# A change to a kernel

A Trainium2 kernel in Tile for eight cores. Each change is traced through the code before it is run; then its result is given, and at the end why.

## The inputs

From the reference program:

~~~python
D_MODEL = 2048
BATCH = 1
SEQ = 512
DEPTH = 1
D_MIX = D_MODEL
D_FOURIER = D_MIX // 2
N_FOURIER_GROUPS = 4
FOURIER_GROUP = D_FOURIER // N_FOURIER_GROUPS
D_MLSTM = D_MIX - D_FOURIER
N_MLSTM_HEADS = 4
HEAD_V = D_MLSTM // N_MLSTM_HEADS
HEAD_QK = HEAD_V // 2
D_QK = N_MLSTM_HEADS * HEAD_QK
N_GATES = 4 * N_MLSTM_HEADS
D_IN = D_FOURIER + 2 * D_QK + 2 * D_MLSTM + N_GATES
CHUNK = 64
D_FF = 5632
CONV_W = 3
N_MOD = 6
EPS = 1e-6
M_INIT = -1e30
kernel_name = "hybrid_fnet_mlstm_convffn_adaln_block"
_drawn_inputs = setup_float32
def setup_float32(seed: int = 0) -> dict:
    key = jax.random.key(0)
    ks = jax.random.split(key, 20)
    f32 = jnp.float32
    H = N_MLSTM_HEADS
    x = jax.random.normal(ks[0], (BATCH, SEQ, D_MODEL), f32)
    c = jax.random.normal(ks[1], (BATCH, D_MODEL), f32)
    w_ada = jax.random.normal(ks[2], (D_MODEL, N_MOD * D_MODEL), f32) * (0.5 * D_MODEL ** -0.5)
    b_ada = 0.02 * jax.random.normal(ks[3], (N_MOD * D_MODEL,), f32)
    norm1_w = 1.0 + 0.02 * jax.random.normal(ks[4], (D_MODEL,), f32)
    w_in = jax.random.normal(ks[5], (D_MODEL, D_IN), f32) * (D_MODEL ** -0.5)
    bi_f = -1.0 + 0.1 * jax.random.normal(ks[6], (H,), f32)
    bf_f = jnp.linspace(3.0, 6.0, H, dtype=f32) + 0.1 * jax.random.normal(ks[7], (H,), f32)
    bi_b = -1.0 + 0.1 * jax.random.normal(ks[8], (H,), f32)
    bf_b = jnp.linspace(3.0, 6.0, H, dtype=f32) + 0.1 * jax.random.normal(ks[9], (H,), f32)
    b_gates = jnp.concatenate([bi_f, bf_f, bi_b, bf_b])
    mlstm_norm_w = 1.0 + 0.02 * jax.random.normal(ks[10], (D_MLSTM,), f32)
    w_out = jax.random.normal(ks[11], (D_MIX, D_MODEL), f32) * (D_MIX ** -0.5)
    norm2_w = 1.0 + 0.02 * jax.random.normal(ks[12], (D_MODEL,), f32)
    w_up = jax.random.normal(ks[13], (D_MODEL, 2 * D_FF), f32) * (D_MODEL ** -0.5)
    w_conv = jax.random.normal(ks[14], (CONV_W, 2 * D_FF), f32) * (CONV_W ** -0.5)
    b_conv = 0.02 * jax.random.normal(ks[15], (2 * D_FF,), f32)
    w_down = jax.random.normal(ks[16], (D_FF, D_MODEL), f32) * (D_FF ** -0.5)
    norm_f_w = 1.0 + 0.02 * jax.random.normal(ks[17], (D_MODEL,), f32)
    return {"x": x, "c": c, "w_ada": w_ada, "b_ada": b_ada, "norm1_w": norm1_w,
            "w_in": w_in, "b_gates": b_gates, "mlstm_norm_w": mlstm_norm_w, "w_out": w_out,
            "norm2_w": norm2_w, "w_up": w_up, "w_conv": w_conv, "b_conv": b_conv,
            "w_down": w_down, "norm_f_w": norm_f_w}
def setup_float32(seed=0):
    import zlib
    import numpy as np
    out = dict(_drawn_inputs(seed))
    spreads = {}
    factors = {'norm1_w': 8.0, 'mlstm_norm_w': 27.951, 'norm2_w': 8.0, 'b_conv': 8.0, 'norm_f_w': 8.182}
    for name, (base, spread) in spreads.items():
        noise = np.random.default_rng([zlib.crc32(name.encode()), seed]).standard_normal(out[name].shape)
        drawn = base * np.exp(spread * noise) if base else spread * noise
        out[name] = __import__('jax').numpy.asarray(drawn.astype(out[name].dtype))
    for name, factor in factors.items():
        out[name] = (out[name] * factor).astype(out[name].dtype)
    return out
def setup_inputs():
    return {k: jnp.asarray(v).astype(jnp.bfloat16) for k, v in setup_float32(0).items()}
~~~

## The kernel

This version passes the check below. Parts that the changes do not touch are left out, as marked.

~~~python
import ml_dtypes
import numpy as np
import concourse.bass as bass
from concourse import mybir
BF = mybir.dt.bfloat16
F32 = mybir.dt.float32
ALU = mybir.AluOpType
ACT = mybir.ActivationFunctionType
GROUPS = [list(range(8))]
AXES = ("core_a", "core_b", "hbm")
EPS = 1e-6
P = 128
SEQ = 512
FF = 704
NCH = 11
def input_shard_spec():
    return {"w_out": (None, AXES), "w_down": (AXES, None)}
def _tables():
    t = np.arange(512)[:, None].astype(np.float64)
    s = np.arange(512)[None, :].astype(np.float64)
    ang = 2 * np.pi * ((t * s) % 512) / 512
    cs = np.concatenate([np.cos(ang)[:, 0:257], np.sin(ang)[:, 1:256]], axis=1)
# ... lines 23 to 38 left out
def kernel(tc, ins, outs):
# ... lines 40 to 44 left out
    def allgather(dst, src, pat):
        with tc.collective(replica_groups=GROUPS, shared_outs=[dst], sems=1) as cc:
            (recv,) = cc.sems
            inc = cc.remote_dma_broadcast_einops(dst, src, remote_sem=recv, repeat=pat)
            cc.wait_inc(recv, inc, acquire=[dst])
# ... lines 50 to 52 left out
    def load(out_, in_, depth=3, after=None):
# ... lines 54 to 57 left out
        if after is not None:
            tc.add_manual_dep(
# ... lines 60 to 64 left out
        if len(history) >= depth:
            tc.add_manual_dep(
# ... lines 67 to 70 left out
            )
        history.append(getattr(i, "ins", i))
        if small:
            o, s_ = small.pop(0)
            nc.sync.dma_start(out=o, in_=s_)
    def alltoall(dst, src, pat="R P S F -> S P R F"):
        with tc.collective(replica_groups=GROUPS, shared_outs=[dst], sems=1) as cc:
            (recv,) = cc.sems
            inc = cc.remote_dma_broadcast_einops(dst, src, remote_sem=recv, rearrange=pat)
            cc.wait_inc(recv, inc, acquire=[dst])
    ET = mybir.EngineType
    with (
        tc.manual_schedule(engines={ET.PE, ET.SP, ET.Pool, ET.Activation, ET.DVE}),
        tc.sbuf_pool(name="keep", bufs=1) as kp,
        tc.psum_pool(name="pacc", bufs=4) as pacc,
        tc.psum_pool(name="ptp", bufs=2) as ptp,
        tc.psum_pool(name="psm", bufs=2) as psm,
    ):
        pidv = nc.vector.partition_id()
        pidg = nc.gpsimd.partition_id()
        identb = kp.tile([P, 128], BF, name="identb")
        cst = kp.tile([P, 4, 512], BF, name="cst")
        cgsg = kp.tile([P, 2, 256], BF, name="cgsg")
        alt = kp.tile([P, 1], F32, name="alt")
        dp = tc.tile_pool(name="dram", bufs=1, space=bass.MemoryType.DRAM)
        dpool = dp.__enter__()
        wrev = dpool.tile([4, 127, 256], BF, name="wrev")
        ftab = kp.tile([P, 5, 128], F32, name="ftab")
        identf, tri_le, tri_ge = ftab[:, 0, :], ftab[:, 1, :], ftab[:, 2, :]
        ones_f = kp.tile([P, 128], F32, name="ones_f")
        ones_b = kp.tile([P, 128], BF, name="ones_b")
        eps_t = kp.tile([P, 1], F32, name="eps_t")
        nc.vector.memset(ones_f[:], 1.0)
        nc.vector.memset(ones_b[:], 1.0)
        nc.vector.memset(eps_t[:], EPS)
        eph = kp.tile([P, 1], F32, name="eph")
        nc.vector.memset(eph[:], 256 * EPS)
        rt1 = kp.tile([46, 128], BF, name="rt1")
        rt2 = kp.tile([64, 128], BF, name="rt2")
        vec1 = kp.tile([P, 46], F32, name="vec1")
        vec2 = kp.tile([P, 4, NCH], F32, name="vec2")
        bg = kp.tile([P, 16], BF, name="bg")
        nfw = kp.tile([P, 256], BF, name="nfw")
        mnw = kp.tile([P, 128], BF, name="mnw")
        modv = kp.tile([P, 12], F32, name="modv")
        sc = kp.tile([P, 16, 2], BF, name="sc")
        scf = kp.tile([P, 16], F32, name="scf")
        wout = kp.tile([P, 16, 256], BF, name="wout")
        wcs = kp.tile([P, 8, 2, 256], BF, name="wcs")
        wup = kp.tile([P, 16, 1472], BF, name="wup")
        xq = kp.tile([P, 2, 8, 260], F32, name="xq")
        xoT = kp.tile([P, 2, 512], BF, name="xoT")
        small.append((identb[:], d_bf[:, 0:128]))
        small.append((rt1[0:16, :], ins["c"].rearrange("o (k p) -> (o k) p", p=128)))
        small.append((rt1[28:44, :], ins["norm1_w"].rearrange("(k p) -> k p", p=128)))
        wsrc = ins["w_in"].rearrange("(k p) c -> p k c", p=128)
        with (
            tc.sbuf_pool(name="wada", bufs=2) as wap,
            tc.sbuf_pool(name="ph1", bufs=1) as p1,
        ):
            ada_tiles = {}
            ada_src = ins["w_ada"].rearrange("(k p) c -> p k c", p=128)
            def load_ada(i, n=4, tile_=None, after=None):
                t = wap.tile([P, 16, 256], BF, name="wada") if tile_ is None else tile_
                s = 16 // n
                for q in range(n):
                    load(
                        t[:, s * q : s * q + s, :],
                        ada_src[:, s * q : s * q + s, bass.ds(pid * 256 + i * 2048, 256)],
                        depth=5 if i == 0 else 3,
                        after=after if q == 0 else None,
                    )
                ada_tiles[i] = t
            def ada_add(i, ps):
                mo = modv[:, 2 * i : 2 * i + 2]
                nc.vector.tensor_add(mo, ps[:, :, 0], vec1[:, 16 + 2 * i : 18 + 2 * i])
                nc.vector.tensor_add(mo, mo, ps[:, :, 1])
            def ada_pieces(i):
                t = ada_tiles[i]
                ps = psm.tile([P, 2, 2], F32, name="sm")
                def gen():
                    for h in range(2):
                        for k in range(16):
                            nc.tensor.matmul(
                                ps[:, h, :], lhsT=t[:, k, h * 128 : h * 128 + 128], rhs=sc[:, k, :], start=(k == 0), stop=(k == 15)
                            )
                            yield
                return ps, gen()
            def calc_ada(i, add=True):
                t = ada_tiles[i]
                ps = psm.tile([P, 2, 2], F32, name="sm")
# ... lines 162 to 170 left out
                if add:
                    ada_add(i, ps)
                return ps
            wg = p1.tile([P, 16, 16], BF, name="wg")
            wqk = p1.tile([P, 16, 128], BF, name="wqk")
            wuvo = p1.tile([P, 16, 384], BF, name="wuvo")
            xT = p1.tile([P, 16, 512], BF, name="xT")
            pb = p1.tile([P, 4, 384], BF, name="pb")
# ... lines 179 to 181 left out
            for i in range(4):
                if i == 2:
                    pid = nc.sync.partition_id()
                    small.append(
                        (
                            rt1[16:28, :],
# ... lines 188 to 191 left out
                    )
                    small.append((rt1[44:46, :], ins["norm2_w"][bass.ds(pid * 256, 256)].rearrange("(h p) -> h p", p=128)))
                    small.append((bg[:], ins["b_gates"][:].unsqueeze(0).to_broadcast([P, 16])))
                    load_ada(0)
                    load_ada(1)
                xt = px.tile([P, 2048], BF, name=f"xt{i}")
                for q in range(2):
# ... lines 199 to 202 left out
                    )
                xts.append(xt)
            qbase = 1024 + (pid % 2) * 512 + (pid // 2) * 128
            for q in range(2):
                load(wqk[:, 8 * q : 8 * q + 8, :], wsrc[:, 8 * q : 8 * q + 8, bass.ds(qbase, 128)])
            load(wg[:], wsrc[:, :, 4096:4112])
            for q in range(2):
                for b, c0 in enumerate((0, 2048, 3072)):
                    load(
                        wuvo[:, 8 * q : 8 * q + 8, b * 128 : b * 128 + 128],
                        wsrc[:, 8 * q : 8 * q + 8, bass.ds(pid * 128 + c0, 128)],
                    )
                if q == 1:
                    load(ftab[:], d_f[:, :].rearrange("p (a c) -> p a c", a=5))
            load(cst[:], d_bf[:, 128 : 128 + 2048].rearrange("p (a c) -> p a c", a=4))
            small.append((mnw[:], ins["mlstm_norm_w"][bass.ds(pid * 128, 128)].unsqueeze(0).to_broadcast([P, 128])))
            small.append((nfw[:], ins["norm_f_w"][bass.ds(pid * 256, 256)].unsqueeze(0).to_broadcast([P, 256])))
            for q in range(4):
                src = ins["b_conv"] if q == 0 else ins["w_conv"][q - 1]
                r0 = q * NCH
                small.append((rt2[r0 : r0 + 5, :], src[bass.ds(pid * FF, 640)].rearrange("(m p) -> m p", p=128)))
                small.append((rt2[r0 + 5 : r0 + 6, 0:64], src[bass.ds(pid * FF + 640, 64)].unsqueeze(0)))
                small.append((rt2[r0 + 5 : r0 + 6, 64:128], src[bass.ds(pid * FF + 5632 + 640, 64)].unsqueeze(0)))
                small.append(
                    (rt2[r0 + 6 : r0 + 11, :], src[bass.ds(pid * FF + 5632, 640)].rearrange("(m p) -> m p", p=128))
                )
            wmi = p1.tile([P, 4, 256], BF, name="wmi")
            w128 = p1.tile([P, 4, 256], BF, name="w128")
            wmi = p1.tile([P, 4, 256], BF, name="wmi")
            w128 = p1.tile([P, 4, 256], BF, name="w128")
            wmi = p1.tile([P, 4, 256], BF, name="wmi")
            w128 = p1.tile([P, 4, 256], BF, name="w128")
            def load_wout():
                src = ins["w_out"].rearrange("(k p) c -> p k c", p=128)
                nc.sync.dma_start(
                    out=wrev[:], in_=ins["w_out"][0:1024, :].rearrange("(g f) c -> g f c", f=256)[:, 255:128:-1, :]
                )
                grp = ins["w_out"][0:1024, :].rearrange("(g f) c -> f g c", f=256)
                load(wout[:, 0:4, :], src[:, 0:8:2, :])
                load(wout[1:128, 4:8, :], wrev[:].rearrange("g p c -> p g c"))
                load(w128[:], grp[128:129, :, :].to_broadcast([P, 4, 256]))
                load(cgsg[:], d_bf[:, 2176 : 2176 + 1024].rearrange("p (a t c) -> p a t c", a=2, t=2)[:, :, 0, :])
                for q in range(2, 4):
                    load(wout[:, 4 * q : 4 * q + 4, :], src[:, 4 * q : 4 * q + 4, :])
            upsrc = ins["w_up"].rearrange("(k p) c -> p k c", p=128)
            def load_up(c0, c1, after=None, qs=range(4), vs=range(2)):
                for q in qs:
                    for v in vs:
                        load(
                            wup[:, 4 * q : 4 * q + 4, 768 * v + c0 : 768 * v + c1],
                            upsrc[:, 4 * q : 4 * q + 4, bass.ds(pid * FF + v * 5632 + c0, c1 - c0)],
                            after=after if q == qs[0] and v == vs[0] else None,
                        )
            junk = wcs[:, 0:4].rearrange("p a b c -> p (a b c)")
            rx = p1.tile([P, 4], F32, name="rx")
            g1 = p1.tile([P, 16], F32, name="g1")
            shl = p1.tile([P, 16, 2], BF, name="shl")
            wgf = p1.tile([P, 16, 16], F32, name="wgf")
            wg2 = p1.tile([P, 16, 32], BF, name="wg2")
            def x_tile(i):
                xt = xts[i]
                nc.scalar.activation(junk, xt[:], ACT.Square, accum_out=rx[:, i : i + 1])
                for hf in range(2):
                    tp = ptp.tile([P, 8, 128], BF, name="tp")
                    for k in range(8):
                        kk = hf * 8 + k
                        nc.tensor.transpose(tp[:, k, :], xt[:, kk * 128 : kk * 128 + 128], identb[:])
                    nc.vector.tensor_copy(xT[:, hf * 8 : hf * 8 + 8, i * 128 : i * 128 + 128], tp[:])
            def warm(n, src):
                t = pacc.tile([P, 512], F32, name="acc")
                for _ in range(n):
                    nc.tensor.matmul(t[:], lhsT=identb[:], rhs=src, start=True, stop=True)
            x_tile(0)
            x_tile(1)
            tps = ptp.tile([P, 64], BF, name="tp")
# ... lines 278 to 282 left out
            wrm = kp.tile([P, 1], F32, name="wrm")
            nc.scalar.activation(wrm[:], eps_t[:], ACT.Sqrt)
            calc_ada(0)
            calc_ada(1)
# ... lines 287 to 289 left out
            mg = kp.tile([P, 8, 4], F32, name="mg")
# ... lines 291 to 308 left out
            qkh = p1.tile([P, 16, 128], BF, name="qkh")
            qkl = p1.tile([P, 16, 128], BF, name="qkl")
            def split(k0, k1):
                for k in range(k0, k1):
                    nc.scalar.mul(qkh[:, k, :], wqk[:, k, :], g1[:, k : k + 1])
                    nc.vector.scalar_tensor_tensor(
                        out=qkl[:, k, :], in0=wqk[:, k, :], scalar=g1[:, k : k + 1], in1=qkh[:, k, :], op0=ALU.mult, op1=ALU.subtract
                    )
            split(0, 4)
            nc.scalar.activation(rx[:], rx[:], ACT.Sqrt, scale=1.0 / 2048, bias=eps_t[:])
            nc.vector.reciprocal(rx[:], rx[:])
            split(4, 8)
            nc.vector.tensor_tensor(
# ... lines 322 to 325 left out
            rxb = pm_.tile([P, 512], F32, name="mdg")
            split(8, 11)
            rxh = pm_.tile([P, 2, 4], F32, name="rxh")
            rxhb = pm_.tile([P, 4], BF, name="rxhb")
            rxd = pm_.tile([P, 2, 4, 128], BF, name="nmd", bufs=2)
# ... lines 331 to 340 left out
            sw = p1.tile([P, 4], F32, name="sw")
            gsh = p1.tile([P, 16], F32, name="gsh")
            gall = p1.tile([P, 4, 16], F32, name="gall")
            hdv = pidv // 2
            gsel = pm_.tile([P, 4, 4], F32, name="gsel")
            gI = [gsel[:, :, 0], gsel[:, :, 2]]
            fg = pm_.tile([P, 2, 4], F32, name="fg")
            ea = pm_.tile([P, 2, 4], F32, name="ea")
            def gates_shift():
                pgs = psm.tile([P, 16], F32, name="sm")
                for e in range(2):
                    for k in range(16):
                        nc.tensor.matmul(
                            pgs[:],
                            lhsT=shl[:, k, e : e + 1].to_broadcast([P, 128]),
                            rhs=wg[:, k, :],
                            start=(e == 0 and k == 0),
                            stop=(e == 1 and k == 15),
                        )
                nc.vector.tensor_tensor(out=gsh[:], in0=pgs[:], in1=bg[:], op=ALU.add)
            def gates_tile(pg, i):
                for k in range(16):
                    nc.tensor.matmul(
                        pg[:, i, :], lhsT=xT[:, k, i * 128 : i * 128 + 128], rhs=wg2[:, k, :], start=(k == 0), stop=(k == 15)
                    )
# ... lines 366 to 379 left out
            def shift_half(q):
                for m in range(3):
                    for k in range(8 * q, 8 * q + 8):
                        nc.tensor.matmul(
                            psw[:, q, m, :],
                            lhsT=wuvo[:, k, m * 128 : m * 128 + 128],
                            rhs=shl[:, k, :],
                            start=(k % 8 == 0),
                            stop=(k % 8 == 7),
                        )
            brow = p1.tile([P, 384], F32, name="brow")
            Fc = pm_.tile([P, 2, 4], F32, name="Fc")
            av = pm_.tile([P, 2, 4], F32, name="av")
            mrow = [pm_.tile([1, 512], BF, name=f"mrow{d}") for d in range(2)]
            emv = pm_.tile([P, 2, 4], F32, name="emv")
            Dm = [pm_.tile([P, 4, 512], BF, name=f"Dm{d}") for d in range(2)]
            zer = pm_.tile([P, 4], F32, name="zer")
            nc.gpsimd.memset(zer[:], 0.0)
            le = pm_.tile([P, 2, 2, 4], F32, name="le")
            lf = le[:, 0]
            ex = le[:, 1]
            lehl = pm_.tile([P, 2, 2, 2, 4], BF, name="lehl")
            tri_b = pm_.tile([P, 2, 128], BF, name="tri_b")
# ... lines 403 to 419 left out
            def forget_sums():
                pf = psm.tile([P, 2, 4], F32, name="sm")
# ... lines 422 to 433 left out
            arows = [pm_.tile([1, 512], F32, name=f"arow{d}") for d in range(2)]
            def scan_rows(d):
                pr = ptp.tile([1, 512], F32, name="tp")
                for i in range(4):
                    nc.tensor.transpose(pr[0:1, i * 128 : i * 128 + 128], av[:, d, i : i + 1], identf)
                nc.scalar.copy(arows[d][:], pr[:])
            def scan(d):
                arow = arows[d]
                rev = slice(None) if d == 0 else slice(None, None, -1)
                nc.vector.tensor_tensor_scan(
                    out=mrow[d][:, rev],
                    data0=arow[:, rev],
                    data1=arow[:, rev],
                    initial=-1e30,
                    op0=ALU.max,
                    op1=ALU.max,
                )
            def row_max(d):
                mb = ptp.tile([P, 512], F32, name="tp")
                nc.tensor.matmul(mb[:], lhsT=ones_b[0:1, :], rhs=mrow[d][:], start=True, stop=True)
                nmd = pm_.tile([P, 4, 128], F32, name="nmd", bufs=2)
# ... lines 455 to 462 left out
                for i in range(4):
                    lo, hi = ((i + 1) * 128, 512) if d == 0 else (0, i * 128)
                    if hi > lo:
                        nc.scalar.activation(Dm[d][:, i, lo:hi], mb[:, lo:hi], ACT.Exp, scale=-1.0, bias=av[:, d, i : i + 1])
                    nc.scalar.activation(
                        Dm[d][:, i, i * 128 : i * 128 + 128], nmd[:, i, :], ACT.Exp, bias=av[:, d, i : i + 1]
                    )
            def guard():
                pmc = psm.tile([P, 2, 4], F32, name="sm")
# ... lines 472 to 480 left out
                nc.vector.tensor_tensor(out=emv[:], in0=pmc[:], in1=Fc[:], op=ALU.add)
                nc.scalar.activation(emv[:], emv[:], ACT.Exp, scale=-1.0)
            def scale_v(k0, k1):
                for k in range(k0, k1):
                    nc.vector.tensor_scalar(
                        out=wuvo[:, k, :], in0=wuvo[:, k, :], scalar1=g1[:, k : k + 1], scalar2=None, op0=ALU.mult
                    )
            def scale_p(k0, k1):
                for k in range(k0, k1):
                    nc.gpsimd.tensor_scalar(
                        out=wuvo[:, k, :], in0=wuvo[:, k, :], scalar1=g1[:, k : k + 1], scalar2=None, op0=ALU.mult
                    )
            def scale_s(k0, k1):
                for k in range(k0, k1):
                    nc.scalar.mul(wuvo[:, k, :], wuvo[:, k, :], g1[:, k : k + 1])
            pq_ = pacc.tile([P, 512], F32, name="acc")
            for k in range(16):
                nc.tensor.matmul(pq_[:], lhsT=qkh[:, k, :], rhs=xT[:, k, :], start=(k == 0), stop=False)
                nc.tensor.matmul(pq_[:], lhsT=qkl[:, k, :], rhs=xT[:, k, :], start=False, stop=(k == 15))
                if k == 5:
                    gates_shift()
                    pg = psm.tile([P, 4, 32], F32, name="sm")
                if 6 <= k < 10:
                    gates_tile(pg, k - 6)
                if k == 9:
                    gates(pg)
                    nc.scalar.activation(ea[:], fg[:], ACT.Abs)
                    nc.scalar.activation(ea[:], ea[:], ACT.Exp, scale=-1.0)
                    nc.scalar.activation(ea[:], ea[:], ACT.Ln, bias=1.0)
                if k == 10:
                    psw = psm.tile([P, 2, 3, 2], F32, name="sm")
                    shift_half(0)
                    prx = ptp.tile([P, 512], F32, name="tp")
# ... lines 514 to 519 left out
                if k == 13:
                    psq = psm.tile([P, 2], F32, name="sm")
# ... lines 522 to 531 left out
            qf = p1.tile([P, 512], F32, name="qf")
            qhl = p1.tile([P, 2, 512], BF, name="qhl")
            for c0 in (0, 256):
                cs_ = slice(c0, c0 + 256)
                nc.vector.tensor_tensor(out=qf[:, cs_], in0=pq_[:, cs_], in1=rxb[:, cs_], op=ALU.mult)
                nc.scalar.activation(qhl[:, 0, cs_], qf[:, cs_], ACT.Identity, bias=sw[:, 0:1])
            scale_v(12, 14)
            scale_v(15, 16)
            sw2 = p1.tile([P, 2, 3], F32, name="sw2")
# ... lines 541 to 543 left out
            for m in range(3):
                dgb = p1.tile([P, 128], BF, name=f"dgb{m}")
                nc.vector.tensor_scalar(out=dgb[:], in0=identb[:], scalar1=sw[:, m + 1 : m + 2], scalar2=None, op0=ALU.mult)
                dgbs.append(dgb)
            forget_rows()
            for c0 in (0, 256):
# ... lines 550 to 555 left out
            scale_s(10, 12)
            nc.gpsimd.tensor_tensor(out=wmi[:], in0=wout[:, 0:4], in1=wout[:, 4:8], op=ALU.subtract)
            nc.gpsimd.tensor_tensor(out=wout[:, 0:4], in0=wout[:, 0:4], in1=wout[:, 4:8], op=ALU.add)
            nc.gpsimd.tensor_copy(alt[:], cgsg[:, 0, 128:129])
            nc.scalar.activation(wrm[:], eps_t[:], ACT.Exp)
            Pm = Dm
            qk = pm_.tile([P, 2, 2, 512], BF, name="qk")
            def unpack_qk():
                for e in (1, 0):
                    nc.vector.tensor_copy(
                        qk[:, e].rearrange("p b t -> p (b t)"),
                        qks.rearrange("p (g a) t -> p g a t", a=2)[:, bass.ds(hdv, 1), e, :].rearrange("p g t -> p (g t)"),
                    )
                load_ada(4, tile_=xq[:].rearrange("p n r f -> p (n r f)")[:, 0:2048].bitcast(BF).rearrange("p (k c) -> p k c", k=16))
                load_up(0, 256, qs=(0, 1))
                load_up(0, 256, qs=(2,), vs=(0,))
            for i in range(4):
                pa = pacc.tile([P, 384], F32, name="acc")
# ... lines 574 to 590 left out
                if i == 0:
                    forget_sums()
                    pbr = ptp.tile([P, 384], F32, name="tp")
# ... lines 594 to 596 left out
                nc.vector.scalar_tensor_tensor(
                    out=pb[:, i, :], in0=pa[:], scalar=rx[:, i : i + 1], in1=brow[:], op0=ALU.mult, op1=ALU.add
                )
                if i == 2:
                    for t in range(4):
                        st = pacc.tile([P, 512], F32, name="acc")
                        for n, (a, b) in enumerate(((0, 0), (0, 1), (1, 0))):
                            nc.tensor.matmul(
                                st[:], lhsT=qk[:, 1, a, t * 128 : t * 128 + 128], rhs=qk[:, 0, b, :], start=(n == 0), stop=(n == 2)
                            )
                        for d in range(2):
                            lo, hi = (t * 128, 512) if d == 0 else (0, (t + 1) * 128)
                            nc.vector.scalar_tensor_tensor(
                                out=Pm[d][:, t, lo:hi],
                                in0=st[:, lo:hi],
                                scalar=128.0**-0.5,
                                in1=Dm[d][:, t, lo:hi],
                                op0=ALU.mult,
                                op1=ALU.mult,
                            )
                    guard()
                    sgo = pm_.tile([P, 4, 128], F32, name="nmd", bufs=2)
                    nc.scalar.activation(sgo[:, 0:3], pb[:, 0:3, 256:384], ACT.Tanh, scale=0.5)
            nc.scalar.activation(sgo[:, 3], pb[:, 3, 256:384], ACT.Tanh, scale=0.5)
            folds = {}
            def fold(r, pool=ptp):
                g, hf = r // 2, r % 2
                pw = pool.tile([P, 2, 256], F32, name="tp" if pool is ptp else "acc")
                for a, w in enumerate((wout, wmi)):
                    nc.tensor.matmul(
                        pw[:, a, :], lhsT=cgsg[:, a, hf * 128 : hf * 128 + 128], rhs=w[:, g, :], start=True, stop=True
                    )
                folds[r] = pw
            def fold_out(r):
                nc.vector.scalar_tensor_tensor(
                    out=wcs[:, r, 0], in0=w128[:, r // 2, :], scalar=alt[:], in1=folds[r][:, 0], op0=ALU.mult, op1=ALU.add
                )
                nc.scalar.copy(wcs[:, r, 1], folds[r][:, 1])
            nc.gpsimd.tensor_scalar(out=sgo[:], in0=sgo[:], scalar1=8.0, scalar2=8.0, op0=ALU.mult, op1=ALU.add)
            nc.gpsimd.tensor_tensor(
                out=sgo[:], in0=sgo[:], in1=mnw[:].unsqueeze(1).to_broadcast([P, 4, 128]), op=ALU.mult
            )
            def pv_lists(j):
                return ((0, list(range(0, j + 1))), (1, list(range(j, 4))))
            pden = psm.tile([P, 2, 4], F32, name="sm")
            for j in range(4):
                for d, tl in pv_lists(j):
                    for n, i in enumerate(tl):
                        nc.tensor.matmul(
# ... lines 646 to 652 left out
            for j in range(4):
                pv = pacc.tile([P, 2, 128], F32, name="acc")
                for d, tl in pv_lists(j):
                    for n, i in enumerate(tl):
# ... lines 657 to 662 left out
                        )
                pvs.append(pv)
            pf_ = ptp.tile([P, 512], F32, name="tp")
            for t in range(4):
                nc.tensor.matmul(pf_[:], lhsT=pb[:, t, 0:128], rhs=cst[:, t, :], start=(t == 0), stop=(t == 3))
            dn = pm_.tile([P, 2, 4], F32, name="dn")
            nc.vector.scalar_tensor_tensor(out=dn[:], in0=pden[:], scalar=-1.0, in1=emv[:], op0=ALU.mult, op1=ALU.max)
            nc.vector.tensor_tensor(out=dn[:], in0=dn[:], in1=pden[:], op=ALU.max)
            nc.vector.reciprocal(dn[:], dn[:])
            hss = kp.tile([P, 4], F32, name="hss")
            hjk = pm_.tile([P, 128], BF, name="hjk")
            hfa = pm_.tile([P, 4, 128], F32, name="nmd", bufs=2)
            for j in range(4):
                nc.scalar.mul(hfa[:, j, :], pvs[j][:, 0, :], dn[:, 0, j : j + 1])
                nc.vector.scalar_tensor_tensor(
                    out=hfa[:, j, :], in0=pvs[j][:, 1, :], scalar=dn[:, 1, j : j + 1], in1=hfa[:, j, :], op0=ALU.mult, op1=ALU.add
                )
            for j in range(3):
                nc.scalar.activation(hjk[:], hfa[:, j, :], ACT.Square, accum_out=hss[:, j : j + 1])
            hjv = pm_.tile([P, 128], BF, name="hjv")
            nc.vector.scalar_tensor_tensor(
                out=hjv[:], in0=hfa[:, 3, :], scalar=1.0, in1=hfa[:, 3, :], op0=ALU.mult, op1=ALU.mult, accum_out=hss[:, 3:4]
            )
            fab = kp.tile([P, 512], BF, name="fab")
            fabs = kp.tile([P, 8, 512], BF, name="fabs")
            nc.scalar.copy(fab[:], pf_[:])
            nc.scalar.activation(wrm[:], eps_t[:], ACT.Sqrt)
            hsg = kp.tile([P, 8, 4], F32, name="hsg")
            hsb = kp.tile([P, 512], BF, name="hsb")
            hgs = kp.tile([P, 8, 512], BF, name="hgs")
            cc_cm = tc.collective(replica_groups=GROUPS, shared_outs=[hsg[:], fabs[:], hgs[:]], sems=3)
            cc = cc_cm.__enter__()
            def send(n, dst, src):
                inc = cc.remote_dma_broadcast_einops(dst, src, remote_sem=cc.sems[n], repeat="R p f -> S p R f")
                cc.wait_inc(cc.sems[n], inc, acquire=[dst])
            send(0, hsg[:], hss[:])
            send(1, fabs[:], fab[:])
            for r in range(5):
                fold(r, pacc if r else ptp)
            for r in range(3):
                nc.vector.scalar_tensor_tensor(
                    out=wcs[:, r, 0], in0=w128[:, r // 2, :], scalar=alt[:], in1=folds[r][:, 0], op0=ALU.mult, op1=ALU.add
                )
            ps2 = calc_ada(2, add=False)
            hr = kp.tile([P, 4], F32, name="hr")
            hgv = hsg[:].rearrange("p (g e) i -> p g e i", e=2)
            nc.vector.tensor_copy(hr[:], hgv[:, bass.ds(hdv, 1), 0, :].rearrange("p g i -> p (g i)"))
            nc.vector.tensor_tensor(
                out=hr[:], in0=hr[:], in1=hgv[:, bass.ds(hdv, 1), 1, :].rearrange("p g i -> p (g i)"), op=ALU.add
            )
            nc.scalar.activation(hr[:], hr[:], ACT.Sqrt, bias=eph[:])
            ada_add(2, ps2)
            nc.vector.reciprocal(hr[:], hr[:])
            for r in range(3):
                nc.scalar.copy(wcs[:, r, 1], folds[r][:, 1])
            ps4, pieces = ada_pieces(4)
            for _ in range(20):
                next(pieces, None)
            tph = psm.tile([P, 512], BF, name="sm")
            for j in range(4):
                hg = pm_.tile([P, 128], BF, name="hg", bufs=4)
                nc.vector.scalar_tensor_tensor(
                    out=hg[:], in0=hfa[:, j, :], scalar=hr[:, j : j + 1], in1=sgo[:, j, :], op0=ALU.mult, op1=ALU.mult
                )
                nc.tensor.transpose(tph[:, j * 128 : j * 128 + 128], hg[:], identb[:])
                for _ in range(4):
                    next(pieces, None)
            ci = nc.vector.tensor_copy(hsb[:], tph[:])
            load_ada(3, after=getattr(ci, "ins", ci))
            load_up(0, 256, qs=(2,), vs=(1,))
            load_up(0, 256, qs=(3,))
            send(2, hgs[:], hsb[:])
            cc_cm.__exit__(None, None, None)
            fold(5)
            fold(6, pacc)
            fold(7, pacc)
            for r in range(3, 8):
                fold_out(r)
            g2 = kp.tile([P, 2], F32, name="g2")
            gg = kp.tile([P, 2], F32, name="gg")
            def gains(ps4):
                ada_add(4, ps4)
                nc.vector.scalar_tensor_tensor(
                    out=g2[:], in0=modv[:, 8:10], scalar=1.0, in1=vec1[:, 44:46], op0=ALU.add, op1=ALU.mult
                )
                nc.vector.tensor_tensor(out=gg[:], in0=g2[:], in1=modv[:, 4:6], op=ALU.mult)
            pm_cm.__exit__(None, None, None)
        with tc.sbuf_pool(name="ph2", bufs=1, reuse_waits="tile") as p2:
            wdn = p2.tile([P, 6, 2048], BF, name="wdn")
            x1T = p2.tile([P, 2, 512], BF, name="x1T")
            pw_cm = tc.sbuf_pool(name="pw", bufs=1)
            pw = pw_cm.__enter__()
            yp = []
            yg = []
            def up_w(k, m):
                if m < 5:
                    return wup[:, k, m * 128 : m * 128 + 128]
                if m > 5:
                    return wup[:, k, 768 + (m - 6) * 128 : 768 + (m - 5) * 128]
                return wup[:, k, 640:768]
            tps = ptp.tile([P, 64], BF, name="tp")
            nc.tensor.transpose(tps[:, 0:44], rt2[0:44, :], identb[0:44, 0:44])
            nc.vector.tensor_copy(vec2[:], tps[:, 0:44].rearrange("p (a m) -> p a m", a=4))
            ssq = p2.tile([P, 4], F32, name="ssq")
            ssg = p2.tile([P, 8, 4], F32, name="ssg")
# ... lines 768 to 773 left out
            for n in range(2):
                pay = pw.tile([P, 520], BF, name=f"pay{n}")
                nc.gpsimd.memset(pay[:, 512:520], 0.0)
                pays.append(pay)
            pus = {}
            up_last = [None]
            def up_part(m, n, t, rs=range(8)):
                if (m, t) not in pus:
                    pus[m, t] = pacc.tile([P, 512], F32, name="acc")
                w = 256 + t
                for r in rs:
                    up_last[0] = nc.tensor.matmul(
                        pus[m, t][:, 0:w],
                        lhsT=up_w(2 * r + n, m),
                        rhs=xgs[n][:, r, 256 * t : 256 * t + w],
                        start=(n == 0 and r == 0),
                        stop=(n == 1 and r == 7),
                    )
            def fourier(n):
                ns = slice(n * 128, n * 128 + 128)
                pE = pacc.tile([P, 512], F32, name="acc")
                pO = pacc.tile([P, 512], F32, name="acc")
                for r in range(8):
                    nc.tensor.matmul(pE[:, 0:257], lhsT=wcs[:, r, 0, ns], rhs=fabs[:, r, 0:257], start=(r == 0), stop=(r == 7))
                for r in range(8):
                    nc.tensor.matmul(pO[:, 0:255], lhsT=wcs[:, r, 1, ns], rhs=fabs[:, r, 257:512], start=(r == 0), stop=(r == 7))
                ev = pw.tile([P, 257], F32, name=f"ev{n}")
                nc.scalar.copy(ev[:], pE[:, 0:257])
                y = pw.tile([P, 512], F32, name=f"y{n}")
                nc.vector.tensor_tensor(out=y[:, 1:256], in0=ev[:, 1:256], in1=pO[:, 0:255], op=ALU.subtract)
                nc.vector.tensor_tensor(out=y[:, 511:256:-1], in0=ev[:, 1:256], in1=pO[:, 0:255], op=ALU.add)
                nc.scalar.copy(y[:, 0:257:256], ev[:, 0:257:256])
                nc.vector.scalar_tensor_tensor(
                    out=y[:], in0=y[:], scalar=modv[:, 4 + n : 5 + n], in1=xoT[:, n, :], op0=ALU.mult, op1=ALU.add
                )
                if n == 0:
                    gains(ps4)
                z_ = pw.tile([P, 512], F32, name=f"yg{n}")
                nc.scalar.mul(z_[:], y[:], g2[:, n : n + 1])
                yp.append(y)
                yg.append(z_)
            fourier(0)
            fourier(1)
            with tc.collective(replica_groups=GROUPS, shared_outs=[xgs[0], xgs[1], ssg[:]], sems=4) as cc:
                def send(n, dst, src):
                    inc = cc.remote_dma_broadcast_einops(dst, src, remote_sem=cc.sems[n], repeat="R p f -> S p R f")
                    cc.wait_inc(cc.sems[n], inc, acquire=[dst])
                for n in range(2):
                    ns = slice(n * 128, n * 128 + 128)
                    pm1 = pacc.tile([P, 512], F32, name="acc")
                    for r in range(8):
                        nc.tensor.matmul(pm1[:], lhsT=wout[:, 8 + r, ns], rhs=hgs[:, r, :], start=(r == 0), stop=(r == 7))
                    if n == 0:
                        ps3 = calc_ada(3, add=False)
                    for c0, c1 in ((0, 256), (256, 512)) if n == 0 else ((0, 512),):
                        if n == 0 and c0 == 256:
                            ada_add(3, ps3)
                            for h in range(2):
                                nc.gpsimd.tensor_copy(pays[h][:, 512:513], modv[:, 6 + h : 7 + h])
                        nc.vector.scalar_tensor_tensor(
                            out=pays[n][:, c0:c1], in0=pm1[:, c0:c1], scalar=gg[:, n : n + 1], in1=yg[n][:, c0:c1], op0=ALU.mult, op1=ALU.add
                        )
                        c2 = 520 if c1 == 512 else c1
                        send(2 if n else c0 // 256, xgs[n][:, :, c0:c2], pays[n][:, c0:c2])
                    nc.vector.scalar_tensor_tensor(
                        out=x1T[:, n, :], in0=pm1[:], scalar=modv[:, 4 + n : 5 + n], in1=yp[n][:], op0=ALU.mult, op1=ALU.add
                    )
                    sq = pw.tile([P, 512], BF, name=f"sq{n}")
                    sqs.append(sq)
                    nc.scalar.activation(sq[:], x1T[:, n, :], ACT.Square)
                warm(1, fabs[:, 0, :])
                for m in (0, 6):
                    up_part(m, 0, 0)
                pss = psm.tile([P, 4], F32, name="sm")
                for i in range(4):
                    for n in range(2):
                        nc.tensor.matmul(
                            pss[:, i : i + 1], lhsT=sqs[n][:, i * 128 : i * 128 + 128], rhs=ones_b[:, 0:1], start=(n == 0), stop=(n == 1)
                        )
                nc.vector.tensor_copy(ssq[:], pss[:])
                send(3, ssg[:], ssq[:])
            pw_cm.__exit__(None, None, None)
            pt_cm = tc.sbuf_pool(name="pt", bufs=1, reuse_waits="tile")
            pt = pt_cm.__enter__()
            act = pt.tile([P, 6, 512], BF, name="act")
            nc.gpsimd.memset(act[0:64, 5, :], 0.0)
            cb = p2.tile([P, NCH], F32, name="cb")
            z = p2.tile([P, NCH, 514], BF, name="z")
            for m in (0, 6):
                up_part(m, 0, 1)
            load_up(256, 512, after=getattr(up_last[0], "ins", up_last[0]))
            def load_down(after):
                nc.gpsimd.memset(wdn[0:64, 5, :], 0.0)
                for k in range(5):
                    for q in range(2):
                        load(
                            wdn[:, k, q * 1024 : q * 1024 + 1024],
                            ins["w_down"][k * 128 : k * 128 + 128, q * 1024 : q * 1024 + 1024],
                            after=after if k == 0 and q == 0 else None,
                        )
                load(wdn[64:128, 5, :], ins["w_down"][640:704, :])
            r2 = p2.tile([P, 4], F32, name="r2")
            nc.vector.reduce_sum(r2[:], ssg[:].rearrange("p r i -> p i r"), axis=mybir.AxisListType.X)
            nc.scalar.activation(r2[:], r2[:], ACT.Sqrt, scale=1.0 / 2048, bias=eps_t[:])
            nc.vector.reciprocal(r2[:], r2[:])
            dg2 = p2.tile([P, 2, 4, 128], BF, name="dg2")
            for i in range(4):
# ... lines 881 to 886 left out
            r2b = p2.tile([P, 512], F32, name="r2b")
# ... lines 888 to 900 left out
            def conv(m):
                t1 = pt.tile([P, 512], F32, name="t1", bufs=2)
                nc.scalar.activation(
                    t1[:], z[:, m, 1:513], ACT.Identity, scale=vec2[:, 2, m : m + 1], bias=cb[:, m : m + 1]
                )
                nc.vector.scalar_tensor_tensor(
                    out=t1[:], in0=z[:, m, 0:512], scalar=vec2[:, 1, m : m + 1], in1=t1[:], op0=ALU.mult, op1=ALU.add
                )
                u = pt.tile([P, 512], BF, name="u", bufs=2)
# ... lines 910 to 914 left out
            def finish_tile(m):
                u = conv(m)
                if m < 5:
                    sil[m] = pt.tile([P, 512], BF, name="sa", bufs=2)
                    nc.scalar.activation(sil[m][:], u[:], ACT.Silu)
                elif m == 5:
                    s5 = pt.tile([P, 512], BF, name="sa", bufs=2)
                    nc.scalar.activation(s5[64:128, :], u[0:64, :], ACT.Silu)
                    nc.vector.tensor_tensor(out=act[64:128, 5, :], in0=s5[64:128, :], in1=u[64:128, :], op=ALU.mult)
                else:
                    nc.vector.tensor_tensor(out=act[:, m - 6, :], in0=sil[m - 6][:], in1=u[:], op=ALU.mult)
# ... lines 926 to 928 left out
            prb = ptp.tile([P, 512], F32, name="tp")
# ... lines 930 to 937 left out
            for q in range(2):
                t = pt.tile([P, 8, 256], BF, name="stg", bufs=2)
                for e in range(2):
# ... lines 941 to 943 left out
                    )
                halves.append(t)
            load_down(None)
            g2b = p2.tile([P, 256], BF, name="g2b")
# ... lines 948 to 950 left out
            acc5 = p2.tile([P, 256], F32, name="acc5")
            a5hl = p2.tile([P, 2, 256], BF, name="a5hl")
            def gate2_part(k0, k1):
                for k in range(k0, k1):
                    w5 = halves[k // 8][:, k % 8, :]
                    if k == 0:
                        nc.vector.tensor_scalar(out=acc5[:], in0=w5, scalar1=scf[:, 0:1], scalar2=None, op0=ALU.mult)
                    else:
                        nc.vector.scalar_tensor_tensor(
                            out=acc5[:], in0=w5, scalar=scf[:, k : k + 1], in1=acc5[:], op0=ALU.mult, op1=ALU.add
                        )
                if k1 == 16:
                    nc.vector.tensor_copy(a5hl[:, 0], acc5[:])
                    nc.vector.tensor_tensor(out=a5hl[:, 1], in0=acc5[:], in1=a5hl[:, 0], op=ALU.subtract)
            unpack(0, r2b)
            x1t = p2.tile([P, 4, 256], BF, name="x1t")
            for n in range(2):
                tp = ptp.tile([P, 512], BF, name="tp")
                for i in range(4):
                    nc.tensor.transpose(tp[:, i * 128 : i * 128 + 128], x1T[:, n, i * 128 : i * 128 + 128], identb[:])
                nc.scalar.copy(x1t[:, :, n * 128 : n * 128 + 128], tp[:].rearrange("p (i c) -> p i c", i=4))
            g2r = p2.tile([P, 256], F32, name="g2r")
            pgr = None
            def gate2_row():
                for e in range(2):
                    nc.tensor.matmul(pgr[:], lhsT=ones_b[:], rhs=a5hl[:, e], start=(e == 0), stop=(e == 1))
                nc.vector.tensor_tensor(out=g2r[:], in0=pgr[:], in1=g2b[:], op=ALU.add)
# ... lines 978 to 1001 left out
            frs = [pt.tile([P, 8, 129], F32, name=f"fr{i}") for i in range(4)]
# ... lines 1003 to 1006 left out
            def down_mm(i, pd, c, ks, first_, last_):
                for n, k in enumerate(ks):
                    nc.tensor.matmul(
                        pd[:],
                        lhsT=act[:, k, i * 128 : i * 128 + 128],
                        rhs=wdn[:, k, c * 512 : c * 512 + 512],
                        start=(first_ and n == 0),
                        stop=(last_ and n == len(ks) - 1),
                    )
            def down_evac(i, pd, c):
                dst = stgs[i][:, 2 * c : 2 * c + 2, :].rearrange("p s c -> p (s c)")
                if i == 0 and c % 2 == 1:
                    nc.vector.tensor_copy(dst, pd[:])
                else:
                    evac_last[0] = nc.scalar.copy(dst, pd[:])
            def exchange(i):
                inc = cc.remote_dma_broadcast_einops(rsts[i], stgs[i][:], remote_sem=cc.sems[i], rearrange="R P S F -> S P R F")
                cc.wait_inc(cc.sems[i], inc, acquire=[rsts[i]])
                return rsts[i]
            red_sum = {}
            evac_last = [None]
            def reduce_sum(i, rst):
                if i == 3:
                    pq = []
                    for h in range(2):
                        ph = psm.tile([P, 128], F32, name="sm")
                        for r in range(8):
                            nc.tensor.matmul(
                                ph[:], lhsT=identb[:], rhs=rst[:, r, h * 128 : h * 128 + 128], start=(r == 0), stop=(r == 7)
                            )
                        pq.append(ph[:])
                else:
                    ta = pt.tile([P, 512], F32, name="t1", bufs=2)
                    tb = pt.tile([P, 512], F32, name="t1", bufs=2)
                    for o, r0 in ((ta, 0), (tb, 4)):
                        nc.vector.tensor_tensor(
                            out=o[:].rearrange("p (r c) -> p r c", r=2), in0=rst[:, r0 : r0 + 2], in1=rst[:, r0 + 2 : r0 + 4], op=ALU.add
                        )
                    nc.vector.tensor_tensor(out=ta[:], in0=ta[:], in1=tb[:], op=ALU.add)
                    pq = tb[:, 0:256]
                    nc.vector.tensor_tensor(out=pq, in0=ta[:, 0:256], in1=ta[:, 256:512], op=ALU.add)
                red_sum[i] = pq if i == 3 else [pq]
            def reduce(i):
                pq = red_sum[i]
                x2 = pt.tile([P, 256], F32, name="x2", bufs=2)
                w = 256 // len(pq)
                for n, part in enumerate(pq):
                    hs = slice(n * w, n * w + w)
                    nc.vector.tensor_tensor(out=x2[:, hs], in0=part, in1=g2r[:, hs], op=ALU.mult)
                    nc.vector.tensor_tensor(out=x2[:, hs], in0=x2[:, hs], in1=x1t[:, i, hs], op=ALU.add)
                fp = pt.tile([P, 129], F32, name="fp", bufs=2)
                jk = pt.tile([P, 256], BF, name="jk")
                nc.scalar.activation(jk[:], x2[:], ACT.Square, accum_out=fp[:, 128:129])
                nc.vector.tensor_tensor(out=fp[:, 0:128].bitcast(BF), in0=x2[:], in1=nfw[:], op=ALU.mult)
                return fp
            def gather(i, fp):
                inc = cc.remote_dma_broadcast_einops(frs[i][:], fp[:], remote_sem=cc.sems[4 + i], repeat="R p f -> S p R f")
                cc.wait_inc(cc.sems[4 + i], inc, acquire=[frs[i][:]])
                return frs[i]
            def emit(i, fr):
                rr = pt.tile([P, 1], F32, name="rr", bufs=2)
                nc.vector.reduce_sum(
                    rr[:], fr[:, :, 128:129].rearrange("p r o -> p (r o)"), axis=mybir.AxisListType.X
                )
                nc.scalar.activation(rr[:], rr[:], ACT.Sqrt, scale=1.0 / 2048, bias=eps_t[:])
                nc.vector.reciprocal(rr[:], rr[:])
                ot = pt.tile([P, 8, 256], BF, name="ot", bufs=2)
                if i == 3:
                    nc.scalar.mul(ot[:, 6:8], fr[:, 6:8, 0:128].bitcast(BF), rr[:])
                    for r0 in (0, 3):
                        nc.vector.tensor_scalar(
                            out=ot[:, r0 : r0 + 3], in0=fr[:, r0 : r0 + 3, 0:128].bitcast(BF), scalar1=rr[:], scalar2=None, op0=ALU.mult
                        )
                        nc.sync.dma_start(
                            out=out[0, i * 128 : i * 128 + 128, r0 * 256 : r0 * 256 + 768],
                            in_=ot[:, r0 : r0 + 3].rearrange("p r c -> p (r c)"),
                        )
                    nc.scalar.dma_start(
                        out=out[0, i * 128 : i * 128 + 128, 1536:2048], in_=ot[:, 6:8].rearrange("p r c -> p (r c)")
                    )
                else:
                    nc.vector.tensor_scalar(out=ot[:], in0=fr[:, :, 0:128].bitcast(BF), scalar1=rr[:], scalar2=None, op0=ALU.mult)
                    nc.sync.dma_start(out=out[0, i * 128 : i * 128 + 128, :], in_=ot[:].rearrange("p r c -> p (r c)"))
            early = (0, 1, 2, 3, 5)
            rst = fr = None
            for i in range(4):
                stgs[i] = pt.tile([P, 8, 256], BF, name="stg", bufs=2)
                if i == 0:
                    pds = [pacc.tile([P, 512], F32, name="acc") for c in range(4)]
                    for c in range(4):
# ... lines 1097 to 1101 left out
                else:
                    for c in range(4):
                        pd = pacc.tile([P, 512], F32, name="acc")
# ... lines 1105 to 1110 left out
                        if c == 3 and i == 1:
                            pgr = psm.tile([P, 256], F32, name="sm")
# ... lines 1113 to 1116 left out
                if i == 0:
                    nc.scalar.activation(wrm[:], eps_t[:], ACT.Sqrt)
                if i == 2:
                    fr = gather(1, reduce(1))
# ... lines 1121 to 1135 left out
~~~

## The check

Each version is built for the chip and then run in the instruction-level simulator with its race detector on. The run must end, and the outputs must be finite and agree with the reference within bounds. A version can fail by a data race, a semaphore race, a deadlock, NaN or inf, wrong values, a read of memory that it has not written, or a refusal by the build. The simulator fills memory that was never written with NaN and refuses most reads of bytes that still belong to an earlier tile. Tile gives a tile its slot at its first write; tiles of one tag take their slots in the order in which the code first writes them, while other ready work may be reordered; a deadlock over slots is found when the kernel is built.

## Change 1, to the kernel above

~~~diff
--- before.py
+++ after.py
@@ -228,10 +228,6 @@
                 )
             wmi = p1.tile([P, 4, 256], BF, name="wmi")
             w128 = p1.tile([P, 4, 256], BF, name="w128")
-            wmi = p1.tile([P, 4, 256], BF, name="wmi")
-            w128 = p1.tile([P, 4, 256], BF, name="w128")
-            wmi = p1.tile([P, 4, 256], BF, name="wmi")
-            w128 = p1.tile([P, 4, 256], BF, name="w128")
             def load_wout():
                 src = ins["w_out"].rearrange("(k p) c -> p k c", p=128)
                 nc.sync.dma_start(
@@ -618,6 +614,7 @@
                     sgo = pm_.tile([P, 4, 128], F32, name="nmd", bufs=2)
                     nc.scalar.activation(sgo[:, 0:3], pb[:, 0:3, 256:384], ACT.Tanh, scale=0.5)
             nc.scalar.activation(sgo[:, 3], pb[:, 3, 256:384], ACT.Tanh, scale=0.5)
+            nc.scalar.activation(wrm[:], eps_t[:], ACT.Sqrt)
             folds = {}
             def fold(r, pool=ptp):
                 g, hf = r // 2, r % 2
@@ -686,7 +683,6 @@
             fab = kp.tile([P, 512], BF, name="fab")
             fabs = kp.tile([P, 8, 512], BF, name="fabs")
             nc.scalar.copy(fab[:], pf_[:])
-            nc.scalar.activation(wrm[:], eps_t[:], ACT.Sqrt)
             hsg = kp.tile([P, 8, 4], F32, name="hsg")
             hsb = kp.tile([P, 512], BF, name="hsb")
             hgs = kp.tile([P, 8, 512], BF, name="hgs")
@@ -711,14 +707,13 @@
                 out=hr[:], in0=hr[:], in1=hgv[:, bass.ds(hdv, 1), 1, :].rearrange("p g i -> p (g i)"), op=ALU.add
             )
             nc.scalar.activation(hr[:], hr[:], ACT.Sqrt, bias=eph[:])
-            ada_add(2, ps2)
             nc.vector.reciprocal(hr[:], hr[:])
             for r in range(3):
                 nc.scalar.copy(wcs[:, r, 1], folds[r][:, 1])
             ps4, pieces = ada_pieces(4)
             for _ in range(20):
                 next(pieces, None)
-            tph = psm.tile([P, 512], BF, name="sm")
+            tph = ptp.tile([P, 512], BF, name="tp")
             for j in range(4):
                 hg = pm_.tile([P, 128], BF, name="hg", bufs=4)
                 nc.vector.scalar_tensor_tensor(
@@ -728,6 +723,7 @@
                 for _ in range(4):
                     next(pieces, None)
             ci = nc.vector.tensor_copy(hsb[:], tph[:])
+            ada_add(2, ps2)
             load_ada(3, after=getattr(ci, "ins", ci))
             load_up(0, 256, qs=(2,), vs=(1,))
             load_up(0, 256, qs=(3,))
@@ -803,6 +799,9 @@
                 nc.vector.tensor_tensor(out=y[:, 1:256], in0=ev[:, 1:256], in1=pO[:, 0:255], op=ALU.subtract)
                 nc.vector.tensor_tensor(out=y[:, 511:256:-1], in0=ev[:, 1:256], in1=pO[:, 0:255], op=ALU.add)
                 nc.scalar.copy(y[:, 0:257:256], ev[:, 0:257:256])
+                yp.append(y)
+            def fourier_gain(n):
+                y = yp[n]
                 nc.vector.scalar_tensor_tensor(
                     out=y[:], in0=y[:], scalar=modv[:, 4 + n : 5 + n], in1=xoT[:, n, :], op0=ALU.mult, op1=ALU.add
                 )
@@ -810,9 +809,9 @@
                     gains(ps4)
                 z_ = pw.tile([P, 512], F32, name=f"yg{n}")
                 nc.scalar.mul(z_[:], y[:], g2[:, n : n + 1])
-                yp.append(y)
                 yg.append(z_)
             fourier(0)
+            fourier_gain(0)
             fourier(1)
             with tc.collective(replica_groups=GROUPS, shared_outs=[xgs[0], xgs[1], ssg[:]], sems=4) as cc:
                 def send(n, dst, src):
@@ -835,6 +834,8 @@
                         )
                         c2 = 520 if c1 == 512 else c1
                         send(2 if n else c0 // 256, xgs[n][:, :, c0:c2], pays[n][:, c0:c2])
+                    if n == 0:
+                        fourier_gain(1)
                     nc.vector.scalar_tensor_tensor(
                         out=x1T[:, n, :], in0=pm1[:], scalar=modv[:, 4 + n : 5 + n], in1=yp[n][:], op0=ALU.mult, op1=ALU.add
                     )
~~~

### Trace

1. Hunks in order.
 - Four repeated `wmi`/`w128` `tile()` lines in p1 (bufs=1) go.
 - A Sqrt on `wrm` moves from after the `fab` copy to after the last Tanh (ACT).
 - `ada_add(2, ps2)` (DVE; `modv[:, 4:6]`, tag "sm") moves from before the `hr` reciprocal to after `ci`.
 - `tph` moves from psm/"sm" to ptp/"tp".
 - `fourier` splits; its gain part becomes `fourier_gain(n)`, with n=0 where it was and n=1 inside the collective that sends `pays`.

2. Tiles `wmi`, `w128`. Did any instruction use a removed tile? Nothing stands between the six calls, so the first four tiles were never written. `load_wout` reads the name `w128` when called, the GpSimd subtract writes `wmi`, and both come later under the last binding. Tile gives a slot at first write, so the removed tiles held none, and no wait went with them.

3. `wrm`. It is a [128,1] kp tile, written only by ACT in the printed lines and read by nothing; `eps_t` is memset at the top. Between the new place and `hr`'s Sqrt, ACT runs copies, muls and Squares. Could a Square see the wrong table? The Trainium skill says a load is placed before each activation that needs one, so only timing moves.

4. Tag "tp", two slots. Printed first writes: `pf_` (A), fold 0 (B, since `r=0` takes ptp), `tph` (A), fold 5 (B), then ph2's `tps` (A).
 - `tph` needs `pf_` read: `nc.scalar.copy(fab[:], pf_[:])`, issued before the sends.
 - Fold 5 needs fold 0's two readers: the DVE `scalar_tensor_tensor` for r=0 and `nc.scalar.copy(wcs[:, r, 1], folds[r][:, 1])`, both ahead of `tph` in code.
 - `tps` needs `ci`, which reads `tph`.
 Can PE block itself? Transpose j waits on `hg[j]`, which waits on `hr`, which waits on the `hsg` gather and an ACT Sqrt. None of those waits on a later PE instruction. Size: 512 bf16 is 1 KiB, inside one bank; pacc 4 + ptp 2 + psm 2 is still eight banks. The output is bf16 as its input is, with even unit-step runs.

5. Tag "sm", two slots: `pden`, `ps2`, `ps4`, then `ps3`, `pss`. `ps4`'s first matmul needs a slot. `ps2` is now live longer, so is one free? `pden` is last read by the `dn` max with `in1=pden[:]`, ahead of the sends on DVE, so `ps4` takes that slot. The 32 pieces run 20 before the loop, then 4+4+4, and the last trip finds none. Next is `ps3`, which needs `ps2` released: `ada_add(2, ps2)` sits on DVE right after `ci`, with no dependence on `ps3`. `pss` needs `ps4`, released by `gains(ps4)` in `fourier_gain(0)`. Formerly `tph` waited for `ps2`; that wait is simply gone. The body of `calc_ada` is left out, but the call with `add=False` is unchanged.

6. `modv[:, 4:6]` readers: `gains` (`in1=modv[:, 4:6]`), `fourier_gain` and the x1T op. All come after `ci` in code, so each sees the moved write. `load_ada(3, after=ci)` depends on `ci`, not on `ada_add`; its weights do not touch `ps2`.

7. `fourier_gain`. `yp.append(y)` now ends `fourier(n)`, so yp[0] exists for `fourier_gain(0)` and yp[1] after `fourier(1)`. `yg` fills 0, then 1. Is yg[1] read before it exists? Loop n=0 uses `yg[0]` and `yp[0]`; `fourier_gain(1)` follows both n=0 sends; n=1 then reads `yg[1]`. Inside the function `if n == 0: gains(ps4)` runs once, before loop n=0 reads `gg` and `fourier_gain(1)` reads `g2`.

8. Values: for n=1, y = y*modv[:,5]+xoT[:,1]. `ada_add(3)` runs earlier now, but writes columns 6:8 only. No printed line rewrites `xoT` or `g2` in between. The pw tiles `y1`, `yg1` are separately named and used before `pw_cm.__exit__`.

9. Cycle test in the collective that sends `pays`. DVE: pay0 halves, gain 1, x1T0, pay1. ACT: ev1 and its y copy, then z1 (waits gain 1), sq0 (waits x1T0). Gain 1 waits on fourier(1)'s ACT copy, already ahead of z1. pacc: pE0, pO0, pE1, pO1, then pm1(0) takes pE0's slot and pm1(1) takes pO0's, both read within `fourier(0)`. No back edge appears. The sends' sources, `pays`, are not touched by gain 1.

10. Weighing: no fault followed. The riskiest access is `tph` in a "tp" slot while folds are live; `nc.scalar.copy(fab[:], pf_[:])` closes it for `tph`, and the r<3 copies for fold 5. A pass is forecast, with the same arithmetic in another order.

Verdict before the run: it passes the check (chance of passing: 93 in 100).

### Result

The version passed the check.

## Why change 1 passed

A near version deadlocked:

~~~text
concourse.bass_interp.DeadlockException: Deadlock detected!
Tile sm_1094 (needed by I-1097, InstMatmult from kernel.py::721) is waiting for a slot of tag 'sm' (without tag= or offset=, a tile's tag is its name) of pool 'psm' (bufs=2); all of that tag's slots are held by sm_1033, sm_1073.
If the tiles on a line above must be live at the same time, raise bufs= for their tag or give some of them another tag.
Core 0, ins I-1098, InstMatmult from kernel.py::154 deadlocked waiting for instruction I-1097, InstMatmult from kernel.py::721 to start in instruction I-1098
[cut]
~~~

From that version to this one:

~~~diff
--- before.py
+++ after.py
@@ -615,4 +615,5 @@
                     nc.scalar.activation(sgo[:, 0:3], pb[:, 0:3, 256:384], ACT.Tanh, scale=0.5)
             nc.scalar.activation(sgo[:, 3], pb[:, 3, 256:384], ACT.Tanh, scale=0.5)
+            nc.scalar.activation(wrm[:], eps_t[:], ACT.Sqrt)
             folds = {}
             def fold(r, pool=ptp):
@@ -683,5 +684,4 @@
             fabs = kp.tile([P, 8, 512], BF, name="fabs")
             nc.scalar.copy(fab[:], pf_[:])
-            nc.scalar.activation(wrm[:], eps_t[:], ACT.Sqrt)
             hsg = kp.tile([P, 8, 4], F32, name="hsg")
             hsb = kp.tile([P, 512], BF, name="hsb")
@@ -707,5 +707,6 @@
                 out=hr[:], in0=hr[:], in1=hgv[:, bass.ds(hdv, 1), 1, :].rearrange("p g i -> p (g i)"), op=ALU.add
             )
-            nc.vector.tensor_scalar(out=hr[:], in0=hr[:], scalar1=256 * EPS, scalar2=-0.5, op0=ALU.add, op1=ALU.pow)
+            nc.scalar.activation(hr[:], hr[:], ACT.Sqrt, bias=eph[:])
+            nc.vector.reciprocal(hr[:], hr[:])
             for r in range(3):
                 nc.scalar.copy(wcs[:, r, 1], folds[r][:, 1])
@@ -713,5 +714,5 @@
             for _ in range(20):
                 next(pieces, None)
-            tph = psm.tile([P, 512], BF, name="sm")
+            tph = ptp.tile([P, 512], BF, name="tp")
             for j in range(4):
                 hg = pm_.tile([P, 128], BF, name="hg", bufs=4)
@@ -1069,6 +1070,6 @@
                     rr[:], fr[:, :, 128:129].rearrange("p r o -> p (r o)"), axis=mybir.AxisListType.X
                 )
-                nc.vector.tensor_scalar(out=rr[:], in0=rr[:], scalar1=1.0 / 2048, scalar2=EPS, op0=ALU.mult, op1=ALU.add)
-                nc.vector.tensor_scalar(out=rr[:], in0=rr[:], scalar1=-0.5, scalar2=None, op0=ALU.pow)
+                nc.scalar.activation(rr[:], rr[:], ACT.Sqrt, scale=1.0 / 2048, bias=eps_t[:])
+                nc.vector.reciprocal(rr[:], rr[:])
                 ot = pt.tile([P, 8, 256], BF, name="ot", bufs=2)
                 if i == 3:
~~~

The riskiest place is `tph`, because the change also moves `ada_add(2, ps2)` behind `ci = nc.vector.tensor_copy(hsb[:], tph[:])`. Pool psm has `bufs=2`. At the `hg` loop `ps2` waits for `ada_add(2, ps2)`, and `ps4` waits for `gains(ps4)`, later still.

In the near version `tph = psm.tile(...)` needed a third slot of tag "sm". The message names it: `sm_1094`, first written by the transposes, waits while `sm_1033` and `sm_1073` (`ps2` and `ps4`, the last two tiles of the tag written before it) hold both slots. `ps2` could be freed only by a DVE instruction queued behind `ci`; `ci` reads `tph`. The next `ada_pieces` matmul, I-1098, is stuck behind the transpose on PE. That is a closed cycle.

Here `tph = ptp.tile([P, 512], BF, name="tp")` draws from the other pool. Its slot is freed by `nc.scalar.copy(fab[:], pf_[:])`, which depends on nothing later, so `ada_add(2, ps2)` may follow `ci`. In the kernel before the change `tph` stood in "sm" too, protected by `ada_add(2, ps2)` running ahead of the `hr` reciprocal. The rule is a slot rule: a tile gets its slot at its first write, and a full tag makes it wait for a release. It comes from the builder's message together with the code.

On a chip. No chip run of this version is shown, and a pass in the simulator leaves that open.

The trace in hindsight. The forecast was right. Steps 4 and 5 decided it: `pf_` frees the "tp" slot, and the "sm" order without `tph` leaves `ps4` the slot of `pden`. Recounting gives 20+4+4+4=32 pieces, two "tp" slots in the order stated, and eight banks. 

Step 5 notes that the `tph` wait on `ps2` "is simply gone", but does not say that with `ada_add(2, ps2)` behind `ci` this wait would have closed a cycle; the near run shows it.

Step 5 rests partly on `calc_ada`, whose middle is left out, though its tile and `ada_add` call are printed. The result settles the slot doubts for this build only.

To carry over. When a PSUM tile's evacuation is moved later on a queue, list what holds each slot of that tag at every later first write of the tag, and check that one slot is free or has a release that does not wait behind an instruction needing that write.
